# One transformer layer with convolution, attention, memory attention and a gated feed-forward

A Trainium2 kernel in Tile, and a series of changes to it. Each change is traced through the code, then its result is given.

The kernel keeps activations as 128-partition tiles in 48 SBUF slots that `Slots` hands out first in, first out. `dense` multiplies weight blocks by activations, each split into a high and a low part, in three products that accumulate in PSUM banks 0 to 2 or 3 to 5, and vector, scalar and GpSimd instructions evict and split the results. The sample rows of memory attention run as `mem_sample` generators, which `Background` steps between and inside the large products with cost budgets; their small matmuls use banks 6 and 7. The stores made through `store` and the two-step DMAs of `bounce` are queued in `later` and issued by `flush`, at the head of each `dense` and of each memory-attention pass. The framework derives the semaphores from the order in which the code writes its accesses, so a read written before its producer is not held back for it.

## The inputs

The reference program's inputs, by name, type and shape:

~~~text
x_prompt: float32 [1, 1024, 1024]
x_sample: float32 [8, 1, 1024]
mem_prompt: float32 [1, 256, 1024]
cache_k: float32 [1, 20, 128, 2, 128]
cache_v: float32 [1, 20, 128, 2, 128]
cache_idx_k: float32 [1, 20, 128, 64]
cache_mem_k: float32 [1, 8, 256, 4, 256]
cache_mem_v: float32 [1, 8, 256, 4, 256]
state_conv: float32 [1, 8, 2, 1024]
page_table: int32 [8, 2]
g_mix: float32 [1, 1024]
w_in: float32 [1, 1024, 6980]
conv_w: float32 [1, 3, 1024]
w_conv_out: float32 [1, 1024, 1024]
w_attn_out: float32 [1, 1024, 1024]
w_o: float32 [1, 1024, 1024]
g_mem: float32 [1, 1024]
g_mem_kv: float32 [1, 1024]
w_mq: float32 [1, 1024, 1024]
w_mk: float32 [1, 1024, 1024]
w_mv: float32 [1, 1024, 1024]
w_mo: float32 [1, 1024, 1024]
g_ffn: float32 [1, 1024]
w_gate: float32 [1, 1024, 2816]
w_up: float32 [1, 1024, 2816]
w_down: float32 [1, 2816, 1024]
g_final: float32 [1024]
~~~

## The kernel

This version passes the check below. Parts that the changes do not touch are left out, as marked.

~~~python
from collections import deque
import numpy as np
import concourse.bass as bass
import concourse.tile as tile
from concourse import mybir
F32 = mybir.dt.float32
F32R = mybir.dt.float32r
BF16 = mybir.dt.bfloat16
I32 = mybir.dt.int32
AF = mybir.ActivationFunctionType
ALU = mybir.AluOpType
AX = mybir.AxisListType
T = 1032
NS = 8
CH = 344
EPS = 1e-6
NEG = -1e30
SENT = -3e38
WID = 1040
NSLOT = 48
XAHEAD = 4
SLOT_SIDE = 0.5
D_FF = 2816
HEAD_ORDER = (4, 5, 6, 7, 0, 1, 2, 3)
FF_GROUPS = (5, 5, 4, 4, 4)
OFF = dict(c_in=0, c_b=1024, c_c=2048, q=3072, k=4096, v=4352, iq=4608, ik=4864, iw=4928, ga=4932, gb=5956)
def weight_plan():
    plan = []
    def full(name, off, o):
        for k in range(8):
            plan.append((name, k, off + o * 128))
    def halves(name):
        for kh in range(2):
            for o in range(8):
                for k in range(4):
                    plan.append((name, kh * 4 + k, o * 128))
# ... lines 37 to 46 left out
    def conv_out(qt):
        for o in range(8):
            for j in (2 * qt, 2 * qt + 1):
                plan.append(("w_conv_out", j, o * 128))
    for j in range(8):
        full("w_in", OFF["c_in"], j)
        if j % 2 == 0 and j > 0:
            conv_out(j // 2 - 1)
        full("w_in", OFF["c_c"], j)
# ... lines 56 to 73 left out
    f0 = 0
    for n in FF_GROUPS:
        for f in range(f0, f0 + n):
            full("w_gate", 0, f)
# ... lines 78 to 81 left out
        f0 += n
    assert len(plan) % 8 == 0
    return plan
PE_STEP = "pe"
class Slots:
    def __init__(self, pool):
        self.pool = pool
        self.q = deque(range(NSLOT))
        self.n = 0
        self.low = NSLOT
    def get(self, dt=F32, width=WID):
        i = self.q.popleft()
        self.n += 1
        self.low = min(self.low, len(self.q))
        t = self.pool.tile([128, width], dt, name=f"t{self.n}", tag=f"s{i}")
        return t, i
    def put(self, s):
        self.q.append(s[1])
class Weights:
    def __init__(self, nc, slots, ws):
        self.nc, self.slots, self.ws = nc, slots, ws
        self.n = ws.shape[0]
        self.raw, self.H, self.L = {}, {}, {}
        self.loaded = self.split = self.cur = 0
        self.bi = 8
        self.ahead = 4
        self.sahead = 2
        self.lo_engines = [nc.gpsimd]
        self.closing = []
        self.limit = self.n
    def load_to(self, n):
        while self.loaded < min(n, self.n, self.limit):
            s = self.slots.get()
            self.nc.sync.dma_start(s[0][:, :1024], self.ws[self.loaded])
            self.raw[self.loaded] = s
            self.loaded += 1
    def split_to(self, n):
        nc = self.nc
        n = min(n, self.n, self.limit)
        self.load_to(n)
        while self.split < n:
            u = self.split
            raw = self.raw.pop(u)
            h, l = self.slots.get(F32R), self.slots.get(F32R)
            nc.scalar.activation(h[0][:, :1024], raw[0][:, :1024], AF.Copy)
            eng = self.lo_engines[u % len(self.lo_engines)]
            eng.tensor_tensor(l[0][:, :1024], raw[0][:, :1024], h[0].bitcast(F32)[:, :1024], op=ALU.subtract)
            self.slots.put(raw)
            self.H[u], self.L[u] = h, l
            self.split += 1
    def take(self, n):
        out = []
        for _ in range(n):
            if self.bi == 8:
                self.load_to(self.cur + 1 + self.ahead)
                self.split_to(self.cur + self.sahead)
                self.bi = 0
                self.cur += 1
            u = self.cur - 1
            b = slice(self.bi * 128, self.bi * 128 + 128)
            out.append((self.H[u][0][:, b], self.L[u][0][:, b]))
            self.bi += 1
            if self.bi == 8:
                self.closing.append(u)
        return out
    def close(self):
        for u in self.closing:
            self.slots.put(self.H.pop(u))
            self.slots.put(self.L.pop(u))
        self.closing = []
class Background:
    def __init__(self):
        self.gens = []
        self.blocked = []
        self.pending = []
    def add(self, g):
        self.gens.append(g)
    def start(self, g):
        self.gens.append(g)
        self.step(g)
    def step(self, g):
        try:
            c = next(g)
        except StopIteration:
            self.gens.remove(g)
            return None
        if c == PE_STEP:
            self.blocked.append(g)
            return None
        return c
    def pe(self):
        gens, self.blocked = self.blocked, []
        for g in gens:
            self.step(g)
            self.pending.append(g)
    def consume(self):
        gens, self.pending = self.pending, []
        for g in gens:
            self.step(g)
    def pump(self, budget, pe=True):
        self.consume()
        for g in list(self.gens):
            while budget > 0 and g not in self.blocked:
                c = self.step(g)
                if c is None:
                    break
                budget -= c
        if pe:
            self.pe()
    def drain(self):
        while self.gens:
            self.pump(1e9)
def c3(ap, n=CH):
    return ap.rearrange("p (c n) -> p c n", n=n)
def build(tc, A):
    nc = tc.nc
    pools = []
    def open_pool(**kw):
        p = tc.tile_pool(**kw)
        pools.append(p)
        return p.__enter__()
# ... lines 203 to 208 left out
    PS = psum.tile([128, 8, 512], F32, name="PS")
    S = Slots(main)
    W = Weights(nc, S, A["ws"])
    bg = Background()
    V, ACT, G, PE = nc.vector, nc.scalar, nc.gpsimd, nc.tensor
    later = []
    def flush():
        for f in later:
            f()
        later.clear()
    def store(dst, src, slot=None):
        def go():
            nc.sync.dma_start(dst, src)
            if slot is not None:
                S.put(slot)
        later.append(go)
    gains = const.tile([128, 5, 8], F32, name="gains")
    cw = const.tile([128, 8, 3], F32, name="cw")
    st = const.tile([128, 8, NS, 2], F32, name="st")
    pti = const.tile([1, 16], I32, name="pti")
    nc.sync.dma_start(gains, A["gains"])
    ones = const.tile([128, 128], F32, name="ones")
    warm = const.tile([128, 8], F32, name="warm")
    V.memset(ones, 1.0)
    ACT.activation(warm, ones[:, 0:8], AF.Square)
    GMIX, GKV, GMEM, GFFN, GFIN = range(5)
    def gain(i, k):
        return gains[:, i, k:k + 1]
    memr = [S.get(), S.get()]
    xs = []
    def load_mem(a):
        nc.sync.dma_start(memr[a][0][:, :1024], A["memT"][:, 4 * a:4 * a + 4, :].rearrange("p k m -> p (k m)"))
    def load_x():
        if len(xs) < 8:
            xs.append(S.get())
            nc.sync.dma_start(xs[-1][0][:, :T], A["xT"][len(xs) - 1])
    load_mem(0)
    W.load_to(1)
    load_mem(1)
    W.load_to(3)
    for n in range(4, 9):
        load_x()
        W.load_to(n)
    nc.sync.dma_start(cw, A["cw"])
    nc.sync.dma_start(st, A["st"])
    nc.sync.dma_start(pti, A["pt"])
    ident = const.tile([128, 128], F32, name="ident")
    G.memset(ident, 0.0)
    G.affine_select(out=ident, in_=ident, pattern=[[-1, 128]], compare_op=ALU.not_equal, fill=1.0, base=0,
                    channel_multiplier=1)
    def selector(rows, inner, name):
        s = const.tile([rows, rows * inner], F32, name=name)
        G.memset(s, 0.0)
        v = s.rearrange("p (a b) -> p a b", b=inner)
        G.affine_select(out=v, in_=v, pattern=[[-1, rows], [0, inner]], compare_op=ALU.not_equal, fill=1.0, base=0,
                        channel_multiplier=1)
        return s
# ... lines 266 to 268 left out
    selT32 = const.tile([32, 8], F32, name="selT32")
    selT64 = const.tile([64, 8], F32, name="selT64")
    hsel = const.tile([32, 4], F32, name="hsel")
    V.tensor_reduce(hsel, ident[0:32, 0:32].rearrange("p (b h) -> p h b", h=4), axis=AX.X, op=ALU.add)
    caus = const.tile([128, 256], BF16, name="caus")
    G.memset(caus, 0.0)
    G.affine_select(out=caus[:, 128:256], in_=caus[:, 128:256], pattern=[[-1, 128]], compare_op=ALU.is_ge, fill=NEG,
                    base=0, channel_multiplier=1)
    iwc = const.tile([128, 9, 4], F32, name="iwc")
    co = const.tile([128, 8, 18], F32, name="co")
    m8 = const.tile([128, 2, 8], F32, name="m8")
# ... lines 280 to 283 left out
    sv = const.tile([128, 12], F32, name="sv")
    sr = const.tile([128, 12], F32, name="sr")
    stt = const.tile([128, 12], F32, name="stt")
    def rstd_sum(sq, gp, ng):
        for g in range(ng):
            PE.matmul(PS[0:gp, 6, g:g + 1], sq[:, g * gp:(g + 1) * gp], ones[:, 0:1], start=True, stop=True)
    def rstd_chain(gp, ng, src=None):
        v, r, t = sv[0:gp, 0:ng], sr[0:gp, 0:ng], stt[0:gp, 0:ng]
        V.tensor_scalar(v, PS[0:gp, 6, 0:ng] if src is None else src, 1.0 / 1024, EPS, op0=ALU.mult, op1=ALU.add)
        ACT.activation(t, v, AF.Sqrt)
        V.reciprocal(r, t)
        V.tensor_tensor(t, r, r, op=ALU.mult)
        V.scalar_tensor_tensor(t, t, -0.5, v, op0=ALU.mult, op1=ALU.mult)
        V.scalar_tensor_tensor(r, t, 1.5, r, op0=ALU.add, op1=ALU.mult)
        dg = S.get()
        d = dg[0][0:gp, 0:ng * gp].rearrange("p (g n) -> p g n", n=gp)
        V.tensor_tensor(d, ident[0:gp, 0:gp].unsqueeze(1).to_broadcast([gp, ng, gp]),
                        r.unsqueeze(2).to_broadcast([gp, ng, gp]), op=ALU.mult)
        return dg
    def rstd_rows(dg, gp, dst, width, chunk):
        for i, c in enumerate(range(0, width, chunk)):
            b = 6 + i % 2
            PE.matmul(PS[:, b, :chunk], ones[0:gp, :], dg[0][0:gp, c:c + chunk], start=True, stop=True)
            (V.tensor_copy if i % 2 == 0 else ACT.copy)(dst[:, c:c + chunk], PS[:, b, :chunk])
        S.put(dg)
    flip = [0]
    def dbank():
        flip[0] ^= 1
        return 3 * flip[0]
    def dense(n, rhs, budget=0.0, hooks=None):
        blocks = W.take(n)
        flush()
        b = dbank()
        for k in range(n):
            bh, bl = blocks[k]
            h, l = rhs[k]
            for p, (w, x) in enumerate(((bh, h), (bh, l), (bl, h))):
                for c in range(3):
                    PE.matmul(PS[:, b + c, :CH], w, x[0][:, c * CH:(c + 1) * CH], start=(k == 0 and p == 0),
                              stop=(k == n - 1 and p == 2))
            if hooks and k in hooks:
                hooks[k]()
        W.close()
        if budget:
            bg.pump(budget)
        return PS[:, b:b + 3, :CH]
    def full(s):
        return c3(s[0][:, :T])
    def put_pairs(hl):
        for h, l in hl:
            S.put(h)
            S.put(l)
    def split_sb(src, scale=None, lo=None, width=T):
        h, l = S.get(F32R), S.get(F32R)
        ACT.activation(h[0][:, :width], src[0][:, :width], AF.Copy, scale=1.0 if scale is None else scale)
        hf = h[0].bitcast(F32)[:, :width]
        if scale is None:
            (lo or G).tensor_tensor(l[0][:, :width], src[0][:, :width], hf, op=ALU.subtract)
        else:
            V.scalar_tensor_tensor(l[0][:, :width], src[0][:, :width], scale, hf, op0=ALU.mult, op1=ALU.subtract)
        return h, l
    def split_ps(ps):
        h, l = S.get(F32R), S.get(F32R)
        ACT.activation(full(h), ps, AF.Copy)
        V.tensor_tensor(full(l), ps, c3(h[0].bitcast(F32)[:, :T]), op=ALU.subtract)
        return h, l
    mh, ml = [S.get(F32R), S.get(F32R)], [S.get(F32R), S.get(F32R)]
    msq = [S.get(), S.get()]
    W.lo_engines = [G, V]
    W.sahead = 3
    for k in range(8):
        a, c = k // 4, (k % 4) * 256
# ... lines 356 to 363 left out
    mrs = const.tile([128, 2], F32, name="mrs")
# ... lines 365 to 369 left out
    def x_square(k):
        xsq[k] = S.get()
        ACT.activation(xsq[k][0][:, :T], xs[k][0][:, :T], AF.Square)
    def x_accum(k):
        if k == 0:
            xacc[0] = xsq[0]
        else:
            V.tensor_tensor(xacc[0][0][:, :T], xacc[0][0][:, :T], xsq[k][0][:, :T], op=ALU.add)
            S.put(xsq[k])
    def evict_mk(j):
        dst = mstage[j // 4][0][:, (j % 4) * 256:(j % 4) * 256 + 256]
        V.tensor_tensor(dst, PS[:, j % 6, :256], mR[0][:, :256], op=ALU.mult)
        if j % 4 == 3:
            a = j // 4
            store(mkT[4 * a:4 * a + 4].rearrange("k p m -> p k m"),
                  mstage[a][0][:, :1024].rearrange("p (k m) -> p k m", m=256), mstage[a])
    dgm = None
    for j in range(8):
# ... lines 388 to 394 left out
        for p, (w, x) in enumerate(((0, mh), (0, ml), (1, mh))):
            for k in range(8):
                a, c = k // 4, (k % 4) * 256
                PE.matmul(PS[:, j % 6, :256], blocks[k][w], x[a][0][:, c:c + 256], start=(k == 0 and p == 0),
                          stop=(k == 7 and p == 2))
        W.close()
        if j == 0:
            V.tensor_tensor(msq[0][0][:, :1024], msq[0][0][:, :1024], msq[1][0][:, :1024], op=ALU.add)
            V.tensor_tensor(msq[0][0][:, :512], msq[0][0][:, :512], msq[0][0][:, 512:1024], op=ALU.add)
            V.tensor_tensor(msq[0][0][:, :256], msq[0][0][:, :256], msq[0][0][:, 256:512], op=ALU.add)
            S.put(msq[1])
        if j == 1:
            rstd_sum(msq[0][0], 128, 2)
            dgm = rstd_chain(128, 2)
            V.tensor_copy(mrs, sr[:, 0:2])
            S.put(msq[0])
# ... lines 411 to 422 left out
    def xnorm(k):
        V.scalar_tensor_tensor(xs[k][0][:, :T], xs[k][0][:, :T], gain(GMIX, k), xR[0][:, :T], op0=ALU.mult, op1=ALU.mult)
    for half in range(2):
        for kp in range(4):
# ... lines 427 to 429 left out
            for p in range(3):
                for kk in range(2):
# ... lines 432 to 435 left out
                    for m in range(2):
                        PE.matmul(PS[:, 2 * half + m, :], x[a][0][:, c + 128 * m:c + 128 * m + 128], w,
                                  start=(k == 0 and p == 0), stop=(k == 7 and p == 2))
            W.close()
            step = 4 * half + kp
# ... lines 441 to 478 left out
    iknew = const.tile([64, NS], F32, name="iknew")
    V.tensor_copy(iknew, iks[0][0:64, 0:NS])
    store(A["o_ikT"], iks[0][0:64, :T], iks)
    iqs = const.tile([64, NS, 4], F32, name="iqs")
# ... lines 483 to 490 left out
    vnew = const.tile([NS, 256], F32, name="vnew")
# ... lines 492 to 550 left out
    bias2 = const.tile([128, 384], BF16, name="bias2")
# ... lines 552 to 584 left out
    cst = const.tile([128, 2, NS], F32, name="cst")
    def conv_out(qt, cv):
        for o in range(8):
            ps = dense(2, cv, 1.0)
            if qt == 0:
                acc[o] = S.get()
                ACT.activation(full(acc[o]), ps, AF.Copy)
            else:
                V.tensor_tensor(full(acc[o]), ps, full(acc[o]), op=ALU.add)
        put_pairs(cv)
# ... lines 595 to 627 left out
    ma = dram.tile([8, 128, T], F32, name="ma")
    sbd = dram.tile([8, 128, T], F32, name="sbd")
# ... lines 630 to 641 left out
    b8 = const.tile([NS, 264], F32, name="b8")
    ks_new = const.tile([128, 2, NS], F32, name="ks_new")
    q_s = const.tile([128, NS, 8], F32, name="q_s")
    def page(i):
        return nc.sync.value_load(pti[0:1, i:i + 1], min_val=0, max_val=A["ck"].shape[0] - 1)
    def sample_index():
# ... lines 648 to 669 left out
        iw32 = const.tile([32, 8], F32, name="iw32")
# ... lines 671 to 680 left out
        sm8 = const.tile([NS, 8], F32, name="sm8")
# ... lines 682 to 703 left out
    SCQ = 128 ** -0.5
    q = []
    vr = []
    ast = const.tile([128, 8, 4], F32, name="ast")
    combos = [((0, 7), (0, 0)), ((1, 7), (1, 0)), ((0, 6), (1, 1)), ((1, 6), (0, 1)), ((0, 5), (1, 2)), ((1, 5), (0, 2)),
              ((0, 4), (1, 3)), ((1, 4), (0, 3))]
    def bias_of(i):
        return bias[i] if i > 1 else (caus[:, 0:256] if i == 1 else caus[:, 128:256])
# ... lines 712 to 717 left out
    NT, NSS = len(tsteps), len(ssteps)
    def s_bank(x):
        return 6 if x < 8 else 2 * (x % 2)
# ... lines 721 to 735 left out
    def s_max(x):
        n, z, g, i, hh = ssteps[x]
        wd = 128 * (i + 1)
        a = ast[:, x % 8, :]
        b = s_bank(x)
        src = PS[:, b:b + 2, :].rearrange("p a n -> p (a n)")[:, :wd]
        V.tensor_tensor_reduce(out=probs[n, z, hh], in0=src, in1=bias_of(i), scale=1.0, scalar=SENT, op0=ALU.add,
                               op1=ALU.max, accum_out=a[:, 0:1])
        V.tensor_scalar(a[:, 1:2], a[:, 0:1], -SCQ, None, op0=ALU.mult)
    def s_exp(x):
        n, z, g, i, hh = ssteps[x]
        a = ast[:, x % 8, :]
        p = probs[n, z, hh]
        ACT.activation(p, p, AF.Exp, bias=a[:, 1:2], scale=SCQ, accum_out=a[:, 2:3])
    def s_norm(x):
        n, z, g, i, hh = ssteps[x]
        a = ast[:, x % 8, :]
        p = probs[n, z, hh]
        V.reciprocal(a[:, 3:4], a[:, 2:3])
        G.tensor_scalar(p, p, a[:, 3:4], 1.0, op0=ALU.mult, op1=ALU.mult)
    def t_mm(x):
        n, z, g, i, kb = tsteps[x]
        for hh in range(4):
            PE.transpose(PS[:, 4 + x % 2, 128 * hh:128 * hh + 128], probs[n, z, hh][:, 128 * kb:128 * kb + 128], ident)
        ptile[x] = (S.get(F32R), S.get(F32R))
        if kb == i:
            for key in [k for k in pslots if k[:2] == (n, z)]:
                S.put(pslots.pop(key))
    def t_hi(x):
        ACT.copy(ptile[x][0][0][:, :512], PS[:, 4 + x % 2, :])
    def t_lo(x):
        th, tl = ptile[x]
        V.tensor_tensor(tl[0][:, :512], PS[:, 4 + x % 2, :], th[0].bitcast(F32)[:, :512], op=ALU.subtract)
    def pv_mm(x):
        n, z, g, i, kb = tsteps[x]
        th, tl = ptile.pop(x)
        vh, vl = vr[kb // 4]
        vs = slice((kb % 4) * 256 + 128 * g, (kb % 4) * 256 + 128 * g + 128)
        for pp, (a, b) in enumerate(((vh, th), (vh, tl), (vl, th))):
            PE.matmul(PS[:, 6 + z, :], a[0][:, vs], b[0][:, :512], start=kb == 0 and pp == 0, stop=kb == i and pp == 2)
        S.put(th)
        S.put(tl)
# ... lines 778 to 790 left out
    def pre_score(x):
        s_mm(x)
        s_max(x)
        if x >= 1:
            s_exp(x - 1)
        if x >= 2:
            s_norm(x - 2)
    vraw = []
    def load_v(a):
        raw = S.get()
        nc.sync.dma_start(raw[0][:, :1024].rearrange("p (a c) -> p a c", c=256),
                          A["o_v"][512 * a:512 * a + 512].rearrange("(a p) c -> p a c", p=128))
        vraw.append(raw)
# ... lines 804 to 826 left out
    sst = const.tile([64, 16], F32, name="sst")
# ... lines 828 to 845 left out
    def sample_attend():
# ... lines 847 to 887 left out
        o = PS[0:64, 7, 256:512]
        PE.matmul(o, pss[0][0:NS, 512:576], vnew, start=True, stop=False)
        for b in range(NS):
            v = vp[b // 2][0][:, :1024].rearrange("p (b g c) -> p b g c", b=2, g=2)
            for pg in range(2):
                n = 2 * b + pg
                PE.matmul(o, lp[0][:, 64 * n:64 * n + 64], v[:, b % 2, pg, :], start=False, stop=n == 15)
            if b in (1, 3, 5):
                yield 14 + b // 2
# ... lines 897 to 909 left out
        S.put(pss)
    def load(src, width=T):
        s = S.get()
        nc.sync.dma_start(s[0][:, :width], src)
        return s
    sched = {}
    for x in range(NT):
        n, r = divmod(x, 9)
        if r < 8 and 8 * (n + 1) + r < NSS:
            sched[x] = 8 * (n + 1) + r
    last = [7, 6]
    sgen = sample_attend()
    snext = 0
    for x in range(NT):
        if x == 1:
            vr.append(split_sb(vraw[1], width=1024))
            S.put(vraw[1])
        if x >= snext:
# ... lines 928 to 953 left out
    def finish_attention():
        pv_mm(NT - 1)
        o_evict(NT - 2)
        o_evict(NT - 1)
        put_pairs(vr)
# ... lines 959 to 961 left out
    for o in range(8):
        ps = dense(8, qo, hooks={0: finish_attention} if o == 0 else None)
        t, m = nxt
        if o < 7:
            nxt = (load(sbd[o + 1]), load(ma[o + 1]))
        V.tensor_tensor(full(t), ps, full(t), op=ALU.mult)
        V.tensor_tensor(t[0][:, :T], t[0][:, :T], m[0][:, :T], op=ALU.add)
        S.put(m)
        mg.append(split_sb(t))
        S.put(t)
    put_pairs(q)
    x1d = dram.tile([8, 128, T], F32, name="x1d")
    def residual_gemm(src, xsrc, gi, spill, budget=0.0, hooks=None):
        xx = [load(xsrc[0])]
        hl = []
        acc = [None]
        for kh in range(2):
            for o in range(8):
                if kh == 0 and o < 7:
                    xx.append(load(xsrc[o + 1]))
                ps = dense(4, src[4 * kh:4 * kh + 4], budget, hooks if kh == 0 and o == 0 else None)
                V.tensor_tensor(full(xx[o]), ps, full(xx[o]), op=ALU.add)
                if kh == 1:
                    hl.append(split_sb(xx[o], scale=gain(gi, o)))
                    s = S.get()
                    ACT.activation(s[0][:, :T], xx[o][0][:, :T], AF.Square)
                    if o == 0:
                        acc[0] = s
                    else:
                        G.tensor_tensor(acc[0][0][:, :T], acc[0][0][:, :T], s[0][:, :T], op=ALU.add)
                        S.put(s)
                    if spill is not None:
                        store(spill[o], xx[o][0][:, :T], xx[o])
            put_pairs(src[4 * kh:4 * kh + 4])
            bg.drain()
            budget = 0.0
        return xx, hl, acc[0]
    def norm_hooks(sq):
        R = S.get()
        box = []
        def h0():
            rstd_sum(sq[0], 86, 12)
            box.append(rstd_chain(86, 12))
            S.put(sq)
        def h1():
            rstd_rows(box[0], 86, R[0], T, CH)
        return R, h0, h1
    xx, hl, sq = residual_gemm(mg, A["xT"], GMEM, x1d)
    R, h0, h1 = norm_hooks(sq)
    qm_s = const.tile([128, 8, NS], F32, name="qm_s")
    qm = []
    qlast = []
    def split_q(t):
        qm.append(split_sb(t))
        S.put(t)
    def evict_q(o, ps, now=True):
        t = S.get()
        V.tensor_tensor(full(t), ps, full(R), op=ALU.mult)
        V.tensor_copy(qm_s[:, o, :], t[0][:, 0:NS])
        if now:
            split_q(t)
        else:
            qlast.append(t)
    SCM = 256 ** -0.5
    bd = dram.tile([4, 2, 128, 16], F32, name="bd")
    sm = const.tile([8, 4, 4], F32, name="sm")
    xjobs = [(src, hd, part) for w in (0, 2) for src in ("cmk", "cmv") for hd in (w, w + 1) for part in range(4)]
    xtiles = {}
    junk = const.tile([128, 256], F32, name="junk")
    xnext, xahead = [0], [XAHEAD]
    def fetch(n):
        while xnext[0] < min(n, len(xjobs)):
            src, hd, part = xjobs[xnext[0]]
            s = S.get()
            nc.sync.dma_start(s[0][:, :1024], A[src][hd, part])
            xtiles[src, hd, part] = s
            xnext[0] += 1
    def products(src, hd, rows, dst):
        for part in range(4):
            n = xjobs.index((src, hd, part))
            fetch(n + 1)
            s = xtiles.pop((src, hd, part))
            for x in range(4):
                V.tensor_tensor_reduce(out=junk, in0=s[0][:, 256 * x:256 * x + 256], in1=rows, scale=1.0, scalar=0.0,
                                       op0=ALU.mult, op1=ALU.add, accum_out=dst[:, 4 * part + x:4 * part + x + 1])
                if x < 3:
                    yield 0.46
            S.put(s)
            fetch(n + 1 + xahead[0])
            if part < 3:
                yield 0.46
    def bounce(hd, z, src, dst):
        def go():
            nc.sync.dma_start(bd[hd, z], src)
            nc.sync.dma_start(dst, bd[hd, z].rearrange("(b g) j -> b (g j)", g=16))
        later.append(go)
    def mem_sample(hd):
        P = PS[:, 6 + hd // 2, 256 * (hd % 2):256 * (hd % 2) + 256]
        s = S.get()
        t = s[0]
        rep, rows, sums, p = t[:, 0:256], t[:, 256:512], t[:, 512:528], t[0:NS, 528:784]
        for x in range(2):
            V.tensor_copy(rep[:, 128 * x:128 * x + 128].rearrange("p (b r) -> p b r", r=16),
                          qm_s[:, 2 * hd + x, :].unsqueeze(2).to_broadcast([128, NS, 16]))
        yield PE_STEP
        for x in range(2):
            PE.transpose(P[:, 128 * x:128 * x + 128], rep[:, 128 * x:128 * x + 128], ident)
        yield None
        ACT.copy(rows, P)
        yield None
        yield from products("cmk", hd, rows, sums)
        bounce(hd, 0, sums, p)
        yield None
        m = sm[:, hd, :]
        V.reduce_max(m[:, 0:1], p, axis=AX.X)
        V.tensor_scalar(m[:, 1:2], m[:, 0:1], -SCM, None, op0=ALU.mult)
        ACT.activation(p, p, AF.Exp, bias=m[:, 1:2], scale=SCM, accum_out=m[:, 2:3])
        V.reciprocal(m[:, 3:4], m[:, 2:3])
        V.tensor_scalar(p, p, m[:, 3:4], None, op0=ALU.mult)
        yield None
        yield PE_STEP
        PE.matmul(P, sel128, p, start=True, stop=True)
        yield None
        ACT.copy(rows, P)
        yield None
        yield from products("cmv", hd, rows, sums)
        bounce(hd, 1, sums, p)
        yield None
        yield PE_STEP
        for x in range(2):
            PE.transpose(P[:, 8 * x:8 * x + 8], p[:, 128 * x:128 * x + 128], ident[0:NS, 0:NS])
        yield None
        for x in range(2):
            ACT.copy(qm[2 * hd + x][0][0][:, 0:NS], P[:, 8 * x:8 * x + 8])
        for x in range(2):
            h, l = qm[2 * hd + x]
            V.tensor_tensor(l[0][:, 0:NS], P[:, 8 * x:8 * x + 8], h[0].bitcast(F32)[:, 0:NS], op=ALU.subtract)
        S.put(s)
        done.add(hd)
    done = set()
    ps0 = dense(8, hl, hooks={7: h0})
    ps1 = dense(8, hl, hooks={5: h1})
    evict_q(0, ps0)
    evict_q(1, ps1)
    units = [(hd, gq) for hd in range(4) for gq in range(2)]
    mst = const.tile([128, 3, 16], F32, name="mst")
    mp = {}
    mpt = {}
    def ms_mm(n, xs_):
        hd, gq = units[n]
        b0 = ms_bank(n)
        for x in xs_:
            i = 4 * gq + x
            cs = slice(NS + 128 * i, NS + 128 * i + 128)
            o = PS[:, b0 + x // 2, (x % 2) * 256:(x % 2) * 256 + 256]
            for dt in range(2):
                tq = 2 * hd + dt
                qh, ql = qm[tq]
                kh, kl = mkr[tq // 4]
                kc = slice((tq % 4) * 256, (tq % 4) * 256 + 256)
                for p, (a, b) in enumerate(((qh, kh), (qh, kl), (ql, kh))):
                    PE.matmul(o, a[0][:, cs], b[0][:, kc], start=dt == 0 and p == 0, stop=dt == 1 and p == 2)
    def ms_bank(n):
        return 6 if n == 0 else 2 - 2 * (n % 2)
    def ms_src(n):
        b0 = ms_bank(n)
        return PS[:, b0:b0 + 2, :].rearrange("p a (x n) -> p (a x) n", n=256)
    def ms_max(n):
        m = mst[:, n % 3, :]
        V.tensor_reduce(m[:, 0:4], ms_src(n), axis=AX.X, op=ALU.max)
        V.tensor_scalar(m[:, 4:8], m[:, 0:4], -SCM, None, op0=ALU.mult)
    def ms_exp(n, xs_):
        m = mst[:, n % 3, :]
        if n not in mp:
            mp[n] = S.get()
        for x in xs_:
            ACT.activation(mp[n][0][:, 256 * x:256 * x + 256], ms_src(n)[:, x, :], AF.Exp, bias=m[:, 4 + x:5 + x],
                           scale=SCM, accum_out=m[:, 8 + x:9 + x])
    def ms_norm(n):
        m = mst[:, n % 3, :]
        V.reciprocal(m[:, 12:16], m[:, 8:12])
        for x in range(4):
            pp = mp[n][0][:, 256 * x:256 * x + 256]
            G.tensor_scalar(pp, pp, m[:, 12 + x:13 + x], 1.0, op0=ALU.mult, op1=ALU.mult)
    def mt_mm(n):
        P = mp.pop(n)
        for kh in range(2):
            for x in range(4):
                PE.transpose(PS[:, 4 + kh, 128 * x:128 * x + 128],
                             P[0][:, 256 * x + 128 * kh:256 * x + 128 * kh + 128], ident)
        S.put(P)
        mpt[n] = (S.get(F32R), S.get(F32R))
    def mt_hi(n):
        ACT.copy(mpt[n][0][0][:, :1024], PS[:, 4:6, :].rearrange("p a n -> p (a n)"))
    def mt_lo(n):
        th, tl = mpt[n]
        V.tensor_tensor(tl[0][:, :1024], PS[:, 4:6, :].rearrange("p a n -> p (a n)"), th[0].bitcast(F32)[:, :1024],
                        op=ALU.subtract)
    def mpv(n):
        hd, gq = units[n]
        th, tl = mpt[n]
        for dh in range(2):
            vc = slice(hd * 256 + dh * 128, hd * 256 + dh * 128 + 128)
            for kh in range(2):
                vh, vl = mvr[kh]
                for p, (a, b) in enumerate(((vh, th), (vh, tl), (vl, th))):
                    PE.matmul(PS[:, 6 + dh, :], a[0][:, vc], b[0][:, 512 * kh:512 * kh + 512], start=kh == 0 and p == 0,
                              stop=kh == 1 and p == 2)
        put_pairs([mpt.pop(n)])
    def mo_evict(n):
        hd, gq = units[n]
        cs = slice(NS + 512 * gq, NS + 512 * gq + 512)
        for dh in range(2):
            qh, ql = qm[2 * hd + dh]
            ACT.copy(qh[0][:, cs], PS[:, 6 + dh, :])
            V.tensor_tensor(ql[0][:, cs], PS[:, 6 + dh, :], qh[0].bitcast(F32)[:, cs], op=ALU.subtract)
    bg.start(mem_sample(0))
    fetch(XAHEAD)
    mkr, mvr, raws = [], [], []
    def load_mkv(z):
        raw = S.get()
        if z < 2:
            nc.sync.dma_start(raw[0][:, :1024].rearrange("p (k m) -> p k m", m=256),
                              mkT[4 * z:4 * z + 4].rearrange("k p m -> p k m"))
        else:
            nc.sync.dma_start(raw[0][:, :1024], mvo[128 * (z - 2):128 * (z - 2) + 128])
        raws.append(raw)
    def split_mkv(z):
        (mkr if z < 2 else mvr).append(split_sb(raws[z], width=1024))
        S.put(raws[z])
    def mem_start():
        ms_mm(0, range(4))
        ms_max(0)
        ms_mm(1, range(4))
        ms_max(1)
    def mem_probs():
        ms_exp(0, range(4))
        ms_norm(0)
    for o in range(2, 8):
        hooks = {2: bg.pe, 3: lambda: bg.pump(4.5)}
        if o == 6:
            W.ahead = 1
            xahead[0] = 1
            load_mkv(0)
        if o == 7:
            W.limit = W.cur + 1
            load_mkv(1)
            load_mkv(2)
            hooks = {1: lambda: bg.pump(4.5, False), 4: mem_start, 6: mem_probs}
        ps = dense(8, hl, 0.0, hooks)
        if o < 7:
            bg.pump(4.5)
        else:
            put_pairs(hl)
            load_mkv(3)
        if o == 6:
            split_mkv(0)
        evict_q(o, ps, o < 7)
        if o % 2 == 1:
            bg.start(mem_sample(o // 2))
    S.put(R)
    W.limit = W.n
    W.ahead = 4
    xahead[0] = XAHEAD
    for n in range(8):
        flush()
        if n == 3:
            W.load_to(W.cur + 3)
        if n == 5:
            W.split_to(W.cur + 1)
        if n >= 2:
            mo_evict(n - 2)
        if n + 1 < 8:
            ms_exp(n + 1, range(4))
        bg.pe()
        if n + 2 < 8:
            ms_mm(n + 2, range(4))
        mt_mm(n)
        if n + 1 < 8:
            ms_norm(n + 1)
        bg.consume()
        if n == 0:
            split_mkv(2)
            split_mkv(3)
        if n >= 1:
            mpv(n - 1)
        mt_hi(n)
        if n + 2 < 8:
            ms_max(n + 2)
        mt_lo(n)
        if n == 0:
            split_mkv(1)
        if n == 1:
            split_q(qlast.pop())
        bg.pump(SLOT_SIDE, False)
    put_pairs(mkr)
    def finish_mem():
        mo_evict(6)
        mpv(7)
        mo_evict(7)
        put_pairs(mvr)
    assert {0, 1} <= done
    flip[0] = 1
    xx, hl, sq = residual_gemm(qm, x1d, GFFN, None, 3.5, {1: finish_mem})
    R, h0, h1 = norm_hooks(sq)
    def ffn_gate(pg):
        t, z = S.get(), S.get()
        V.tensor_tensor(full(t), pg, full(R), op=ALU.mult)
        ACT.activation(z[0][:, :T], t[0][:, :T], AF.Sigmoid)
        V.tensor_tensor(t[0][:, :T], t[0][:, :T], R[0][:, :T], op=ALU.mult)
        G.tensor_tensor(t[0][:, :T], t[0][:, :T], z[0][:, :T], op=ALU.mult)
        S.put(z)
        return t
    def ffn_up(t, pu):
        V.tensor_tensor(full(t), pu, full(t), op=ALU.mult)
        r = split_sb(t, lo=V)
        S.put(t)
        return r
    first = True
    for gi, n in enumerate(FF_GROUPS):
        fs = []
        for f in range(n):
            pg = dense(8, hl, hooks={7: h0} if first else None)
            if first:
                pu = dense(8, hl, hooks={5: h1})
                t = ffn_gate(pg)
            else:
                t = ffn_gate(pg)
                pu = dense(8, hl)
            first = False
            fs.append(ffn_up(t, pu))
            if gi == len(FF_GROUPS) - 1 and f == n - 2:
                W.sahead = 4
        last = gi == len(FF_GROUPS) - 1
        if not last:
            for o in range(8):
                ps = dense(n, fs)
                V.tensor_tensor(full(xx[o]), ps, full(xx[o]), op=ALU.add)
            put_pairs(fs)
    put_pairs(hl)
    S.put(R)
    n = FF_GROUPS[-1]
    W.split_to(W.n)
    blocks = W.take(8 * n)
    flush()
    CW = (430, 344, 258)
    sq = S.get()
    yl = [S.get(), S.get()]
    def mm_out(o, c0, cn, b, ks):
        for k in ks:
            bh, bl = blocks[o * n + k]
            fh, fl = fs[k]
            for p, (w, x) in enumerate(((bh, fh), (bh, fl), (bl, fh))):
                PE.matmul(PS[:, b, :cn], w, x[0][:, c0:c0 + cn], start=k == 0 and p == 0, stop=k == n - 1 and p == 2)
    zs = {}
    def ev_out(o, c, c0, cn, b):
        xc = xx[o][0][:, c0:c0 + cn]
        V.tensor_tensor(xc, PS[:, b, :cn], xc, op=ALU.add)
        if o == 0 and c < 2:
            ACT.activation(sq[0][:, c0:c0 + cn], xc, AF.Square)
        else:
            z = S.get()
            ACT.activation(z[0][:, :cn], xc, AF.Square)
            if c < 2:
                G.tensor_tensor(sq[0][:, c0:c0 + cn], sq[0][:, c0:c0 + cn], z[0][:, :cn], op=ALU.add)
                S.put(z)
            else:
                zs[o] = z
        ACT.activation(xc, xc, AF.Copy, scale=gain(GFIN, o))
    def add_squares(o):
        z = zs.pop(o)
        for g in range(3):
            PE.matmul(PS[0:86, 3 + g, 0:1], z[0][:, g * 86:g * 86 + 86], ones[:, 0:1], start=o == 0, stop=o == 7)
        S.put(z)
    def fin_sum(c, c0, cn):
        ng = cn // 86
        if c < 2:
            for g in range(ng):
                PE.matmul(PS[0:86, 6, g:g + 1], sq[0][:, c0 + g * 86:c0 + g * 86 + 86], ones[:, 0:1], start=True, stop=True)
        return rstd_chain(86, ng, None if c < 2 else PS[0:86, 3:6, 0])
    def fin_out(c, c0, cn, dg):
        PE.matmul(PS[:, 7, :cn], ones[0:86, :], dg[0][0:86, 0:cn], start=True, stop=True)
        rr = S.get()
        ACT.copy(rr[0][:, :cn], PS[:, 7, :cn])
        for o in range(8):
            xc = xx[o][0][:, c0:c0 + cn]
            yc = xc if c < 2 else yl[o // 4][0][:, (o % 4) * cn:(o % 4) * cn + cn]
            if o % 4 == 3:
                G.tensor_tensor(yc, xc, rr[0][:, :cn], op=ALU.mult)
            elif c < 2:
                V.tensor_tensor(yc, xc, rr[0][:, :cn], op=ALU.mult)
            else:
                V.tensor_tensor(yc, xc, PS[:, 7, :cn], op=ALU.mult)
            if c < 2:
                nc.sync.dma_start(A["o_yT"][o][:, c0:c0 + cn], xc)
            elif o % 2 == 1:
                (nc.sync if o % 4 == 1 else nc.scalar).dma_start(
                    A["o_yT"][o - 1:o + 1, :, c0:c0 + cn].rearrange("o p n -> p o n"),
                    yl[o // 4][0][:, (o % 4 - 1) * cn:(o % 4 + 1) * cn].rearrange("p (o n) -> p o n", n=cn))
        S.put(rr)
        S.put(dg)
    c0 = 0
    prev = None
    for c, cn in enumerate(CW):
        seq = list(range(8))
        if c == 0:
            for o in range(6):
                mm_out(o, c0, cn, o, range(n - 1))
            for o in range(6):
                mm_out(o, c0, cn, o, [n - 1])
                ev_out(o, c, c0, cn, o)
            seq = [6, 7]
        for o in seq:
            b = (o + 2 * c) % 6 if c < 2 else o % 3
            mm_out(o, c0, cn, b, range(n))
            ev_out(o, c, c0, cn, b)
            if c == 2 and o > 0:
                add_squares(o - 1)
            if prev is not None and o == 1:
                dg = fin_sum(*prev)
            if prev is not None and o == 4:
                fin_out(*prev, dg)
                prev = None
        prev = (c, c0, cn)
        c0 += cn
    add_squares(7)
    fin_out(*prev, fin_sum(*prev))
    W.close()
    ms.__exit__(None, None, None)
    for p in reversed(pools):
        p.__exit__(None, None, None)
    build.low = S.low
OUTS = dict(o_yT=(8, 128, T), o_kT=(2, 128, T), o_v=(1024, 256), o_vs=(NS, 256), o_ikT=(64, T), o_conv=(128, 8, 18),
            o_mkT=(8, 128, 256), o_mv=(256, 1024))
def layout(inputs):
# ... lines 1397 to 1405 left out
    plan = weight_plan()
    ws = np.empty((len(plan) // 8, 128, 8, 128), np.float32)
    for n, (name, k, o) in enumerate(plan):
        ws[n // 8, :, n % 8, :] = mats[name][k * 128:(k + 1) * 128, o:o + 128]
# ... lines 1410 to 1423 left out
def unlayout(o):
    yT = o["o_yT"].reshape(1024, T)
    y_p = yT[:, NS:].T.reshape(1, 1024, 1024)
    y_s = yT[:, :NS].T.reshape(NS, 1, 1024)
# ... lines 1428 to 1440 left out
def kernel(**inputs):
    import concourse.bacc as bacc
    from concourse.bass_utils import run_bass_kernel_spmd
    nc = bacc.Bacc("TRN2", target_bir_lowering=False, num_devices=1)
    arrays, args = {}, {}
    for name, v in layout(inputs).items():
        arrays[f"in_{name}_dram"] = v
        args[name] = nc.dram_tensor(f"in_{name}_dram", v.shape, mybir.dt.from_np(v.dtype), kind="ExternalInput").ap()
    for name, shape in OUTS.items():
        args[name] = nc.dram_tensor(f"out_{name}_dram", shape, F32, kind="ExternalOutput").ap()
# ... lines 1451 to 1455 left out
~~~

## The check

Each version is built for the chip and then run in the instruction-level simulator with its race detector on. The run must end, and the outputs must be finite and agree with the reference within bounds. A version can fail by a data race (a PSUM bank conflict among them), a semaphore race, a deadlock, NaN or inf, wrong values, a read of memory that it has not written, or a refusal by the build. The simulator fills memory that was never written with NaN and refuses most reads of bytes that still belong to an earlier tile. Tile gives a tile its slot at its first write; tiles of one tag take their slots in the order in which the code first writes them, while other ready work may be reordered; a deadlock over slots is found when the kernel is built.

## Change 1, to the kernel above

~~~diff
--- before.py
+++ after.py
@@ -293,8 +293,9 @@
         ACT.activation(t, v, AF.Sqrt)
         V.reciprocal(r, t)
         V.tensor_tensor(t, r, r, op=ALU.mult)
-        V.scalar_tensor_tensor(t, t, -0.5, v, op0=ALU.mult, op1=ALU.mult)
-        V.scalar_tensor_tensor(r, t, 1.5, r, op0=ALU.add, op1=ALU.mult)
+        V.tensor_tensor(t, t, v, op=ALU.mult)
+        V.tensor_scalar(t, t, -0.5, 1.5, op0=ALU.mult, op1=ALU.add)
+        V.tensor_tensor(r, r, t, op=ALU.mult)
         dg = S.get()
         d = dg[0][0:gp, 0:ng * gp].rearrange("p (g n) -> p g n", n=gp)
         V.tensor_tensor(d, ident[0:gp, 0:gp].unsqueeze(1).to_broadcast([gp, ng, gp]),
@@ -1290,8 +1291,6 @@
                 pu = dense(8, hl)
             first = False
             fs.append(ffn_up(t, pu))
-            if gi == len(FF_GROUPS) - 1 and f == n - 2:
-                W.sahead = 4
         last = gi == len(FF_GROUPS) - 1
         if not last:
             for o in range(8):
@@ -1304,7 +1303,7 @@
     W.split_to(W.n)
     blocks = W.take(8 * n)
     flush()
-    CW = (430, 344, 258)
+    CW = (430, 430, 172)
     sq = S.get()
     yl = [S.get(), S.get()]
     def mm_out(o, c0, cn, b, ks):
@@ -1313,7 +1312,6 @@
             fh, fl = fs[k]
             for p, (w, x) in enumerate(((bh, fh), (bh, fl), (bl, fh))):
                 PE.matmul(PS[:, b, :cn], w, x[0][:, c0:c0 + cn], start=k == 0 and p == 0, stop=k == n - 1 and p == 2)
-    zs = {}
     def ev_out(o, c, c0, cn, b):
         xc = xx[o][0][:, c0:c0 + cn]
         V.tensor_tensor(xc, PS[:, b, :cn], xc, op=ALU.add)
@@ -1324,21 +1322,17 @@
             ACT.activation(z[0][:, :cn], xc, AF.Square)
             if c < 2:
                 G.tensor_tensor(sq[0][:, c0:c0 + cn], sq[0][:, c0:c0 + cn], z[0][:, :cn], op=ALU.add)
-                S.put(z)
             else:
-                zs[o] = z
+                for g in range(2):
+                    PE.matmul(PS[0:86, 4 + g, 0:1], z[0][:, g * 86:g * 86 + 86], ones[:, 0:1], start=o == 0, stop=o == 7)
+            S.put(z)
         ACT.activation(xc, xc, AF.Copy, scale=gain(GFIN, o))
-    def add_squares(o):
-        z = zs.pop(o)
-        for g in range(3):
-            PE.matmul(PS[0:86, 3 + g, 0:1], z[0][:, g * 86:g * 86 + 86], ones[:, 0:1], start=o == 0, stop=o == 7)
-        S.put(z)
     def fin_sum(c, c0, cn):
         ng = cn // 86
         if c < 2:
             for g in range(ng):
                 PE.matmul(PS[0:86, 6, g:g + 1], sq[0][:, c0 + g * 86:c0 + g * 86 + 86], ones[:, 0:1], start=True, stop=True)
-        return rstd_chain(86, ng, None if c < 2 else PS[0:86, 3:6, 0])
+        return rstd_chain(86, ng, None if c < 2 else PS[0:86, 4:6, 0])
     def fin_out(c, c0, cn, dg):
         PE.matmul(PS[:, 7, :cn], ones[0:86, :], dg[0][0:86, 0:cn], start=True, stop=True)
         rr = S.get()
@@ -1354,10 +1348,10 @@
                 V.tensor_tensor(yc, xc, PS[:, 7, :cn], op=ALU.mult)
             if c < 2:
                 nc.sync.dma_start(A["o_yT"][o][:, c0:c0 + cn], xc)
-            elif o % 2 == 1:
-                (nc.sync if o % 4 == 1 else nc.scalar).dma_start(
-                    A["o_yT"][o - 1:o + 1, :, c0:c0 + cn].rearrange("o p n -> p o n"),
-                    yl[o // 4][0][:, (o % 4 - 1) * cn:(o % 4 + 1) * cn].rearrange("p (o n) -> p o n", n=cn))
+            elif o % 4 == 3:
+                (nc.sync if o == 3 else nc.scalar).dma_start(
+                    A["o_yT"][o - 3:o + 1, :, c0:c0 + cn].rearrange("o p n -> p o n"),
+                    yl[o // 4][0][:, :4 * cn].rearrange("p (o n) -> p o n", n=cn))
         S.put(rr)
         S.put(dg)
     c0 = 0
@@ -1372,11 +1366,9 @@
                 ev_out(o, c, c0, cn, o)
             seq = [6, 7]
         for o in seq:
-            b = (o + 2 * c) % 6 if c < 2 else o % 3
+            b = (o + 2 * c) % 6 if c < 2 else o % 4
             mm_out(o, c0, cn, b, range(n))
             ev_out(o, c, c0, cn, b)
-            if c == 2 and o > 0:
-                add_squares(o - 1)
             if prev is not None and o == 1:
                 dg = fin_sum(*prev)
             if prev is not None and o == 4:
@@ -1384,7 +1376,6 @@
                 prev = None
         prev = (c, c0, cn)
         c0 += cn
-    add_squares(7)
     fin_out(*prev, fin_sum(*prev))
     W.close()
     ms.__exit__(None, None, None)
~~~

This rewrites the Newton step of `rstd_chain` as four operations, drops the late `W.sahead = 4`, resizes the last output chunks, sums the last chunk's squares inside `ev_out`, and stores four rows per DMA. Two things are to be checked: whether `PS` banks 4 and 5 take no other matmul while the square sums accumulate, and whether all four slices of each `yl` tile are written before its store.

In the last chunk `b` is `o % 4`, so `mm_out` uses banks 0 to 3. The square sums go to `PS[0:86, 4 + g, 0:1]`: one group in bank 4 and one in bank 5, with `start=o == 0` and `stop=o == 7`. The other matmuls during those eight rows are `fin_sum` in bank 6 and `fin_out` in bank 7, for chunk 1. The Trainium skill's page "PSUM — Partial Sum Buffer" says a first matmul clears written bits only in its own bank, so both groups keep their sums. `rstd_chain` reads `PS[0:86, 4:6, 0]` after row 7, two columns for 172 // 86.

For `c == 2`, `yc` is the slice at `(o % 4) * cn` of `yl[o // 4]`. Three slices come from `V`, and the fourth from `G` just above the store at `o % 4 == 3`. The store reads 4 × 172 = 688 of 1040 columns and depends on all four writes; its rows are 0 to 3, then 4 to 7.

The chunks sum to 1032. The four Newton operations still form r(1.5 − 0.5r²v), and `W.split_to(W.n)` still splits every remaining unit.

Verdict: it passes the check.

Result: the version passed the check.

## Change 2, on top of change 1

~~~diff
--- before.py
+++ after.py
@@ -1011,18 +1011,12 @@
     R, h0, h1 = norm_hooks(sq)
     qm_s = const.tile([128, 8, NS], F32, name="qm_s")
     qm = []
-    qlast = []
-    def split_q(t):
-        qm.append(split_sb(t))
-        S.put(t)
-    def evict_q(o, ps, now=True):
+    def evict_q(o, ps):
         t = S.get()
         V.tensor_tensor(full(t), ps, full(R), op=ALU.mult)
         V.tensor_copy(qm_s[:, o, :], t[0][:, 0:NS])
-        if now:
-            split_q(t)
-        else:
-            qlast.append(t)
+        qm.append(split_sb(t))
+        S.put(t)
     SCM = 256 ** -0.5
     bd = dram.tile([4, 2, 128, 16], F32, name="bd")
     sm = const.tile([8, 4, 4], F32, name="sm")
@@ -1062,7 +1056,7 @@
         t = s[0]
         rep, rows, sums, p = t[:, 0:256], t[:, 256:512], t[:, 512:528], t[0:NS, 528:784]
         for x in range(2):
-            V.tensor_copy(rep[:, 128 * x:128 * x + 128].rearrange("p (b r) -> p b r", r=16),
+            G.tensor_copy(rep[:, 128 * x:128 * x + 128].rearrange("p (b r) -> p b r", r=16),
                           qm_s[:, 2 * hd + x, :].unsqueeze(2).to_broadcast([128, NS, 16]))
         yield PE_STEP
         for x in range(2):
@@ -1123,7 +1117,7 @@
                 for p, (a, b) in enumerate(((qh, kh), (qh, kl), (ql, kh))):
                     PE.matmul(o, a[0][:, cs], b[0][:, kc], start=dt == 0 and p == 0, stop=dt == 1 and p == 2)
     def ms_bank(n):
-        return 6 if n == 0 else 2 - 2 * (n % 2)
+        return 6 if n == 0 else 2 * (n % 2)
     def ms_src(n):
         b0 = ms_bank(n)
         return PS[:, b0:b0 + 2, :].rearrange("p a (x n) -> p (a x) n", n=256)
@@ -1188,52 +1182,52 @@
             nc.sync.dma_start(raw[0][:, :1024], mvo[128 * (z - 2):128 * (z - 2) + 128])
         raws.append(raw)
     def split_mkv(z):
-        (mkr if z < 2 else mvr).append(split_sb(raws[z], width=1024))
+        (mkr if z < 2 else mvr).append(split_sb(raws[z], lo=V if z >= 2 else G, width=1024))
         S.put(raws[z])
     def mem_start():
         ms_mm(0, range(4))
         ms_max(0)
-        ms_mm(1, range(4))
-        ms_max(1)
-    def mem_probs():
-        ms_exp(0, range(4))
-        ms_norm(0)
     for o in range(2, 8):
-        hooks = {2: bg.pe, 3: lambda: bg.pump(4.5)}
+        hooks = {1: bg.pe, 3: lambda: bg.pump(4.5)}
         if o == 6:
             W.ahead = 1
             xahead[0] = 1
             load_mkv(0)
         if o == 7:
             W.limit = W.cur + 1
+            split_mkv(0)
             load_mkv(1)
             load_mkv(2)
-            hooks = {1: lambda: bg.pump(4.5, False), 4: mem_start, 6: mem_probs}
+            hooks = {3: lambda: bg.pump(4.5, False), 6: mem_start}
         ps = dense(8, hl, 0.0, hooks)
         if o < 7:
             bg.pump(4.5)
-        else:
+        if o == 7:
             put_pairs(hl)
             load_mkv(3)
-        if o == 6:
-            split_mkv(0)
-        evict_q(o, ps, o < 7)
+            ms_exp(0, range(4))
+            ms_norm(0)
+        evict_q(o, ps)
         if o % 2 == 1:
             bg.start(mem_sample(o // 2))
     S.put(R)
+    split_mkv(2)
+    split_mkv(3)
     W.limit = W.n
     W.ahead = 4
     xahead[0] = XAHEAD
+    ms_mm(1, range(4))
+    ms_max(1)
     for n in range(8):
         flush()
         if n == 3:
             W.load_to(W.cur + 3)
         if n == 5:
             W.split_to(W.cur + 1)
+        if n + 1 < 8:
+            ms_exp(n + 1, range(4))
         if n >= 2:
             mo_evict(n - 2)
-        if n + 1 < 8:
-            ms_exp(n + 1, range(4))
         bg.pe()
         if n + 2 < 8:
             ms_mm(n + 2, range(4))
@@ -1241,19 +1235,14 @@
         if n + 1 < 8:
             ms_norm(n + 1)
         bg.consume()
-        if n == 0:
-            split_mkv(2)
-            split_mkv(3)
         if n >= 1:
             mpv(n - 1)
         mt_hi(n)
         if n + 2 < 8:
             ms_max(n + 2)
         mt_lo(n)
-        if n == 0:
+        if n == 1:
             split_mkv(1)
-        if n == 1:
-            split_q(qlast.pop())
         bg.pump(SLOT_SIDE, False)
     put_pairs(mkr)
     def finish_mem():
~~~

This splits every query at once in `evict_q`, moves the `rep` copies to `G`, swaps the alternating banks of `ms_bank`, and reorders the memory-attention start and splits. Two things are to be checked: whether `ms_mm(1)` writes `PS` banks 2 and 3 only after `evict_q` has read the last `dense` result, and whether `split_mkv(1)` precedes the first `ms_mm` that reads `mkr[1]`.

`ms_bank(1)` is 2, so `ms_mm(1, range(4))` writes banks 2 and 3. A `dense` result lies in banks 0 to 2 or 3 to 5, so each alternating result owns one of those banks. The call stands after the loop over `o`, behind `evict_q(o, ps)` at `o == 7`, whose `V.tensor_tensor` reads the last result; the `o == 6` result was read one pass earlier. The matmuls therefore wait for both reads. Inside the `o == 7` product `mem_start` now runs only the `ms_mm` and `ms_max` of unit 0, in banks 6 and 7, after the pump at block 3 has copied out any pending sample result.

`ms_mm` reads `mkr[tq // 4]` with `tq = 2 * hd + dt`. Units 0 to 3 have `tq` at most 3 and use `mkr[0]`, split before the `o == 7` product. Unit 4 is the first to need `mkr[1]`, and `ms_mm(n + 2)` reaches it in pass 2. `split_mkv(1)` runs at the end of pass 1. Both `mvr` pairs are split before the loop, while `mpv` first runs in pass 1.

Verdict: it passes the check.

Result: the version passed the check.

## Change 3, on top of change 1

~~~diff
--- before.py
+++ after.py
@@ -1123,7 +1123,7 @@
                 for p, (a, b) in enumerate(((qh, kh), (qh, kl), (ql, kh))):
                     PE.matmul(o, a[0][:, cs], b[0][:, kc], start=dt == 0 and p == 0, stop=dt == 1 and p == 2)
     def ms_bank(n):
-        return 6 if n == 0 else 2 - 2 * (n % 2)
+        return 6 if n == 0 else 2 * (n % 2)
     def ms_src(n):
         b0 = ms_bank(n)
         return PS[:, b0:b0 + 2, :].rearrange("p a (x n) -> p (a x) n", n=256)
@@ -1176,7 +1176,7 @@
             qh, ql = qm[2 * hd + dh]
             ACT.copy(qh[0][:, cs], PS[:, 6 + dh, :])
             V.tensor_tensor(ql[0][:, cs], PS[:, 6 + dh, :], qh[0].bitcast(F32)[:, cs], op=ALU.subtract)
-    bg.start(mem_sample(0))
+    bg.add(mem_sample(0))
     fetch(XAHEAD)
     mkr, mvr, raws = [], [], []
     def load_mkv(z):
~~~

This swaps the two bank pairs that `ms_bank` alternates between and registers `mem_sample(0)` with `bg.add`, so its first step waits for a later pump. Two things are to be checked: whether the banks `ms_mm(1)` writes inside `mem_start` are disjoint from those of the `dense` group still accumulating, and whether a `flush` runs between each `bounce` and the next step of that `mem_sample`.

`ms_bank(1)` is now 2, so `ms_mm(1, range(4))` fills banks 2 and 3. `mem_start` is the hook at block 4 of the `o == 7` product, which lies in banks 0 to 2 or 3 to 5. Either way one bank is shared while blocks 5 to 7 are still to be added, so scores would replace partial sums. That is a fault, but the code meets another one at `o == 3`.

`bg.add` leaves `mem_sample(0)` unstarted, so at `o == 2` the hook `2: bg.pe` finds nothing blocked. The pump at block 3 runs it to `PE_STEP` and issues its transposes. The pump after the product copies `rows` and takes ten of the fifteen 0.46 yields of `products`.

At `o == 3` the `flush` opening `dense` finds no bounce. The pump at block 3 takes the other five yields, queues `bounce(hd, 0, sums, p)` and stops. The pump after that same product resumes with `V.reduce_max(m[:, 0:1], p, axis=AX.X)`, and the next `flush` is at `o == 4`. `p` is read while its columns 528 to 783 still belong to an earlier tile of the slot.

Verdict: it reads memory that it has not written, or goes out of bounds.

Result: the version read memory that it had not written, or went out of bounds.

~~~text
RuntimeError: Attempt to read data for sbuf tensor t756_10524 (id: 798) accessed memory that's potentially conflicting with
  - t672_9463 (line 96, 
~~~

## Change 4, on top of change 2

~~~diff
--- before.py
+++ after.py
@@ -1023,7 +1023,7 @@
     xjobs = [(src, hd, part) for w in (0, 2) for src in ("cmk", "cmv") for hd in (w, w + 1) for part in range(4)]
     xtiles = {}
     junk = const.tile([128, 256], F32, name="junk")
-    xnext, xahead = [0], [XAHEAD]
+    xnext = [0]
     def fetch(n):
         while xnext[0] < min(n, len(xjobs)):
             src, hd, part = xjobs[xnext[0]]
@@ -1039,12 +1039,9 @@
             for x in range(4):
                 V.tensor_tensor_reduce(out=junk, in0=s[0][:, 256 * x:256 * x + 256], in1=rows, scale=1.0, scalar=0.0,
                                        op0=ALU.mult, op1=ALU.add, accum_out=dst[:, 4 * part + x:4 * part + x + 1])
-                if x < 3:
-                    yield 0.46
+                yield 0.33
             S.put(s)
-            fetch(n + 1 + xahead[0])
-            if part < 3:
-                yield 0.46
+            fetch(n + 1 + XAHEAD)
     def bounce(hd, z, src, dst):
         def go():
             nc.sync.dma_start(bd[hd, z], src)
@@ -1073,7 +1070,6 @@
         ACT.activation(p, p, AF.Exp, bias=m[:, 1:2], scale=SCM, accum_out=m[:, 2:3])
         V.reciprocal(m[:, 3:4], m[:, 2:3])
         V.tensor_scalar(p, p, m[:, 3:4], None, op0=ALU.mult)
-        yield None
         yield PE_STEP
         PE.matmul(P, sel128, p, start=True, stop=True)
         yield None
@@ -1170,7 +1166,7 @@
             qh, ql = qm[2 * hd + dh]
             ACT.copy(qh[0][:, cs], PS[:, 6 + dh, :])
             V.tensor_tensor(ql[0][:, cs], PS[:, 6 + dh, :], qh[0].bitcast(F32)[:, cs], op=ALU.subtract)
-    bg.start(mem_sample(0))
+    bg.add(mem_sample(0))
     fetch(XAHEAD)
     mkr, mvr, raws = [], [], []
     def load_mkv(z):
@@ -1182,42 +1178,41 @@
             nc.sync.dma_start(raw[0][:, :1024], mvo[128 * (z - 2):128 * (z - 2) + 128])
         raws.append(raw)
     def split_mkv(z):
-        (mkr if z < 2 else mvr).append(split_sb(raws[z], lo=V if z >= 2 else G, width=1024))
+        (mkr if z < 2 else mvr).append(split_sb(raws[z], lo=V if z == 2 else G, width=1024))
         S.put(raws[z])
     def mem_start():
         ms_mm(0, range(4))
         ms_max(0)
     for o in range(2, 8):
-        hooks = {1: bg.pe, 3: lambda: bg.pump(4.5)}
         if o == 6:
             W.ahead = 1
-            xahead[0] = 1
             load_mkv(0)
         if o == 7:
             W.limit = W.cur + 1
             split_mkv(0)
             load_mkv(1)
             load_mkv(2)
-            hooks = {3: lambda: bg.pump(4.5, False), 6: mem_start}
-        ps = dense(8, hl, 0.0, hooks)
+        ps = dense(8, hl, 0.0, {6: lambda: mem_start()} if o == 7 else None)
         if o < 7:
-            bg.pump(4.5)
+            bg.pump(7.0, o < 6)
         if o == 7:
             put_pairs(hl)
+            S.put(R)
             load_mkv(3)
             ms_exp(0, range(4))
+        evict_q(o, ps)
+        if o == 7:
             ms_norm(0)
-        evict_q(o, ps)
         if o % 2 == 1:
-            bg.start(mem_sample(o // 2))
-    S.put(R)
+            bg.add(mem_sample(o // 2))
     split_mkv(2)
+    split_mkv(1)
     split_mkv(3)
     W.limit = W.n
     W.ahead = 4
-    xahead[0] = XAHEAD
     ms_mm(1, range(4))
     ms_max(1)
+    bg.pump(0.5, False)
     for n in range(8):
         flush()
         if n == 3:
@@ -1241,9 +1236,7 @@
         if n + 2 < 8:
             ms_max(n + 2)
         mt_lo(n)
-        if n == 1:
-            split_mkv(1)
-        bg.pump(SLOT_SIDE, False)
+        bg.pump(2.0, False)
     put_pairs(mkr)
     def finish_mem():
         mo_evict(6)
~~~

This replaces the hooked pumps with one larger pump per `dense`, changes the yields in `products` and `mem_sample`, fixes the prefetch at `XAHEAD`, defers generator starts, and returns `R` earlier. Two things are to be checked: whether the slot of `R` goes to no new tile before the last `evict_q` reads it, and whether a `flush` separates each `bounce` from its generator's next step.

`S.put` appends to the queue and `S.get` takes from its front. At `o == 7`, `put_pairs(hl)` returns sixteen tiles and `S.put(R)` queues behind them. Before `evict_q` reads `R` there are three gets: the raw tile of `load_mkv(3)`, `mp[0]` in `ms_exp(0)`, and `t`. At least sixteen slots stand in front of the slot of `R`, so no new tile has it at that read.

`products` now yields 0.33 sixteen times, and the next step queues the bounce and yields `None`, which ends that generator's turn. Each `dense` opens with `flush` and is followed by at most one pump. Head 0 bounces after `o == 3` and `o == 5`, and head 1 after `o == 6`; the flushes at 4, 6 and 7 precede their resumptions, including `bg.pump(0.5, False)`.

Each `n` pass has one flush, then one pump: head 1 bounces in pass 2 and head 2 in pass 4. In `residual_gemm`, heads 2 and 3 bounce at `o == 0` and head 3 again at `o == 3`, each before another `dense`. Head 3 ends at `o == 5`, so `bg.drain()` finds no generator.

Verdict: it passes the check.

Result: the version passed the check.

## Change 5, on top of change 2

~~~diff
--- before.py
+++ after.py
@@ -18,8 +18,7 @@
 SENT = -3e38
 WID = 1040
 NSLOT = 48
-XAHEAD = 4
-SLOT_SIDE = 0.5
+XAHEAD = 5
 D_FF = 2816
 HEAD_ORDER = (4, 5, 6, 7, 0, 1, 2, 3)
 FF_GROUPS = (5, 5, 4, 4, 4)
@@ -156,9 +155,6 @@
         self.pending = []
     def add(self, g):
         self.gens.append(g)
-    def start(self, g):
-        self.gens.append(g)
-        self.step(g)
     def step(self, g):
         try:
             c = next(g)
@@ -1023,7 +1019,7 @@
     xjobs = [(src, hd, part) for w in (0, 2) for src in ("cmk", "cmv") for hd in (w, w + 1) for part in range(4)]
     xtiles = {}
     junk = const.tile([128, 256], F32, name="junk")
-    xnext, xahead = [0], [XAHEAD]
+    xnext = [0]
     def fetch(n):
         while xnext[0] < min(n, len(xjobs)):
             src, hd, part = xjobs[xnext[0]]
@@ -1039,12 +1035,9 @@
             for x in range(4):
                 V.tensor_tensor_reduce(out=junk, in0=s[0][:, 256 * x:256 * x + 256], in1=rows, scale=1.0, scalar=0.0,
                                        op0=ALU.mult, op1=ALU.add, accum_out=dst[:, 4 * part + x:4 * part + x + 1])
-                if x < 3:
-                    yield 0.46
+                yield 0.33
             S.put(s)
-            fetch(n + 1 + xahead[0])
-            if part < 3:
-                yield 0.46
+            fetch(n + 1 + XAHEAD)
     def bounce(hd, z, src, dst):
         def go():
             nc.sync.dma_start(bd[hd, z], src)
@@ -1073,7 +1066,6 @@
         ACT.activation(p, p, AF.Exp, bias=m[:, 1:2], scale=SCM, accum_out=m[:, 2:3])
         V.reciprocal(m[:, 3:4], m[:, 2:3])
         V.tensor_scalar(p, p, m[:, 3:4], None, op0=ALU.mult)
-        yield None
         yield PE_STEP
         PE.matmul(P, sel128, p, start=True, stop=True)
         yield None
@@ -1170,7 +1162,7 @@
             qh, ql = qm[2 * hd + dh]
             ACT.copy(qh[0][:, cs], PS[:, 6 + dh, :])
             V.tensor_tensor(ql[0][:, cs], PS[:, 6 + dh, :], qh[0].bitcast(F32)[:, cs], op=ALU.subtract)
-    bg.start(mem_sample(0))
+    bg.add(mem_sample(0))
     fetch(XAHEAD)
     mkr, mvr, raws = [], [], []
     def load_mkv(z):
@@ -1182,42 +1174,41 @@
             nc.sync.dma_start(raw[0][:, :1024], mvo[128 * (z - 2):128 * (z - 2) + 128])
         raws.append(raw)
     def split_mkv(z):
-        (mkr if z < 2 else mvr).append(split_sb(raws[z], lo=V if z >= 2 else G, width=1024))
+        (mkr if z < 2 else mvr).append(split_sb(raws[z], lo=V if z == 2 else G, width=1024))
         S.put(raws[z])
     def mem_start():
         ms_mm(0, range(4))
         ms_max(0)
     for o in range(2, 8):
-        hooks = {1: bg.pe, 3: lambda: bg.pump(4.5)}
         if o == 6:
             W.ahead = 1
-            xahead[0] = 1
             load_mkv(0)
         if o == 7:
             W.limit = W.cur + 1
             split_mkv(0)
             load_mkv(1)
             load_mkv(2)
-            hooks = {3: lambda: bg.pump(4.5, False), 6: mem_start}
-        ps = dense(8, hl, 0.0, hooks)
+        ps = dense(8, hl, 0.0, {6: lambda: mem_start()} if o == 7 else None)
         if o < 7:
-            bg.pump(4.5)
+            bg.pump(7.0, o < 6)
         if o == 7:
             put_pairs(hl)
+            S.put(R)
             load_mkv(3)
             ms_exp(0, range(4))
+        evict_q(o, ps)
+        if o == 7:
             ms_norm(0)
-        evict_q(o, ps)
         if o % 2 == 1:
-            bg.start(mem_sample(o // 2))
-    S.put(R)
+            bg.add(mem_sample(o // 2))
     split_mkv(2)
+    split_mkv(1)
     split_mkv(3)
     W.limit = W.n
     W.ahead = 4
-    xahead[0] = XAHEAD
     ms_mm(1, range(4))
     ms_max(1)
+    bg.pump(0.5, False)
     for n in range(8):
         flush()
         if n == 3:
@@ -1241,9 +1232,7 @@
         if n + 2 < 8:
             ms_max(n + 2)
         mt_lo(n)
-        if n == 1:
-            split_mkv(1)
-        bg.pump(SLOT_SIDE, False)
+        bg.pump(2.0, False)
     put_pairs(mkr)
     def finish_mem():
         mo_evict(6)
~~~

This raises `XAHEAD` to 5 for all fetches, removes the yield before the second `PE_STEP`, replaces hooked pumps and `bg.start` with larger pumps and `bg.add`, and moves `split_mkv(1)` and `S.put(R)` earlier. Two things are to be checked: whether `Slots` always has a free slot at `o == 6` and `o == 7`, and whether a `flush` falls between each `bounce` and its generator's next step.

At `o == 5` head 0 runs jobs 8 to 11 before head 1's jobs 4 to 7, so `fetch(n + 1 + XAHEAD)` reaches 17. Jobs 5 to 7 and 12 to 16 remain, 8 tiles. At `o == 6` the slots hold `hl` 16, `R` 1, `qm` 12, two `mem_sample` tiles, those 8 and one `raws` tile. With `W.sahead = 2` the weights peak at 7 while one unit is split: 47 in all. At `o == 7` they hold `hl` and `R` 17, `qm` 14, three `mem_sample` tiles, 5 fetched, `mkr[0]` 2, two raw tiles and weights 4: again 47. `W.limit` then stops weight gets until after `put_pairs(hl)`.

A bounce ends its generator's turn, and each `dense` flushes and is followed by at most one pump. Bounces fall after `o` 3 and 5 for head 0 and 6 for head 1, then in pass 2 for head 1 and pass 4 for head 2, each pass opening with `flush`. In `residual_gemm` they fall at `o` 0 for heads 2 and 3 and at 3 for head 3. All end by `o == 5`, before `bg.drain()`.

Verdict: it passes the check.

Result: the version passed the check.

## Change 6, on top of change 2

~~~diff
--- before.py
+++ after.py
@@ -1209,7 +1209,9 @@
             ms_norm(0)
         evict_q(o, ps)
         if o % 2 == 1:
-            bg.start(mem_sample(o // 2))
+            bg.add(mem_sample(o // 2))
+            if o < 7:
+                bg.pump(0.1, False)
     S.put(R)
     split_mkv(2)
     split_mkv(3)
~~~

This registers the later `mem_sample` generators with `bg.add` instead of `bg.start` and, for `o` below 7, follows with `bg.pump(0.1, False)`. Two things are to be checked: whether each new generator reaches its first `PE_STEP` in time for the steps that follow, and whether the added pump resumes no older generator between its `bounce` and the `flush` that issues the DMAs writing `p`.

At `o == 3` the pump after the product has put head 0's `sel128` matmul in `bg.pending`. The added `bg.pump(0.1, False)` copies its `rows` and takes one 0.46 yield, which spends the budget, so head 1 is not stepped. The pump after the `o == 4` product brings head 1 to its first `PE_STEP` and issues its transposes. That is one product later, but its own steps still follow in order.

At `o == 5` the pump at block 3 copies head 1's `rows` and takes ten of its fifteen yields. The pump after the product finishes head 0, takes the other five, queues `bounce(hd, 0, sums, p)` for head 1 and stops on `yield None`. `evict_q` contains no `flush`. Then `bg.add(mem_sample(o // 2))` is followed by the added pump, and head 1 comes first in `bg.gens`.

With 0.1 of budget it resumes at `V.reduce_max(m[:, 0:1], p, axis=AX.X)`. The DMA that writes `p` still sits in `later` until the `flush` at `o == 6`, so the read meets bytes of an earlier tile in that slot.

Verdict: it reads memory that it has not written, or goes out of bounds.

Result: the version read memory that it had not written, or went out of bounds.

~~~text
RuntimeError: Attempt to read data for sbuf tensor t781_10801 (id: 823) accessed memory that's potentially conflicting with
  - t756_10488 (line 96, 
~~~
